# A change to a kernel

A Trainium2 kernel in raw Bass. Each change is traced through the code before it is run; then its result is given, and at the end why.

## The inputs

From the reference program:

~~~python
D_MODEL = 1024
BATCH = 1
SEQ = 256
DEPTH = 1
NORM_EPS = 1e-6
RWKV_HEAD = 64
RWKV_HEADS = D_MODEL // RWKV_HEAD
RWKV_DIM = RWKV_HEADS * RWKV_HEAD
DECAY_LORA = 64
ICLR_LORA = 64
GATE_LORA = 160
GN_EPS = 64e-5
RWKV_SPLIT = (RWKV_DIM, RWKV_DIM, RWKV_DIM, DECAY_LORA, ICLR_LORA, GATE_LORA)
RWKV_COLS = sum(RWKV_SPLIT)
NSA_HEAD = 64
NSA_HEADS = D_MODEL // NSA_HEAD
NSA_GROUPS = 4
NSA_HPG = NSA_HEADS // NSA_GROUPS
NSA_KV = NSA_GROUPS * NSA_HEAD
CMP_BLOCK = 32
CMP_STRIDE = 16
CMP_HIDDEN = 128
SLC_BLOCK = 64
N_SELECT = 16
WINDOW = 512
Q_BLOCK = 128
NSA_SPLIT = (NSA_HEADS * NSA_HEAD,) + (NSA_KV,) * 6 + (3 * NSA_HEADS,)
NSA_COLS = sum(NSA_SPLIT)
GATE_COLS = 2 * D_MODEL
IN_COLS = RWKV_COLS + NSA_COLS + GATE_COLS
D_FF = ((8 * D_MODEL // 3 + 255) // 256) * 256
CONV_W = 3
NEG_INF = -1e30
TINY = 1e-30
FORCE = 1e9
DEPTH_2 = 2
BLOCK = 128
EPS = 1e-6
HEAD_DIM = 64
SB_HEADS = 8
SW_HEADS = 8
SW_KV_HEADS = 2
SW_GROUP = SW_HEADS // SW_KV_HEADS
def setup_inputs(seed=0):
    out = dict(first_inputs(seed))
    for name, value in second_inputs(seed + 1).items():
        if name != "x":
            out[name + "_2"] = value
    return out
def setup_inputs(seed=0):
    import zlib
    import numpy as np
    out = dict(_drawn_inputs(seed))
    spreads = {}
    factors = {'rwkv_ln_b': 3.568,
     'cmp_pos_k': 8.0,
     'ffn_conv_b': 3.046,
     'attn_norm_2': 6.861,
     'ffn_norm_2': 4.414,
     'even_sinks_2': 8.0,
     'mla_q_norm_2': 8.0,
     'mla_kv_norm_2': 8.0,
     'final_norm_2': 2.842}
    for name, (base, spread) in spreads.items():
        noise = np.random.default_rng([zlib.crc32(name.encode()), seed]).standard_normal(out[name].shape)
        drawn = base * np.exp(spread * noise) if base else spread * noise
        out[name] = __import__('jax').numpy.asarray(drawn.astype(out[name].dtype))
    for name, factor in factors.items():
        out[name] = (out[name] * factor).astype(out[name].dtype)
    return out
~~~

## The kernel

This version passes the check below. Parts that the changes do not touch are left out, as marked.

~~~python
from contextlib import ExitStack
import math
import numpy as np
import concourse.bass as bass
from concourse import mybir
F32 = mybir.dt.float32
F32R = mybir.dt.float32r
I32 = mybir.dt.int32
ALU = mybir.AluOpType
ACT = mybir.ActivationFunctionType
AX = mybir.AxisListType.X
P = 128
S = 256
D = 1024
KT = D // P
NB = S // P
HD = 64
H = D // HD
PAIRS = H // 2
CH = 64
NC = S // CH
GROUPS = 4
HPG = H // GROUPS
# ... lines 24 to 26 left out
Q_RANK, KV_RANK, ROPE = 384, 256, 32
# ... lines 28 to 35 left out
SCALE = HD ** -0.5
MLA_SCALE = (HD + ROPE) ** -0.5
KEYS = P + S
PLAN = [("lora", 1), ("rwkv", 16), ("nsa_q", 4), ("nsa_k", 4), ("nsa_v", 2), ("cmp", 2),
# ... lines 40 to 44 left out
U = {}
N_UNITS = 0
for _name, _n in PLAN:
    U[_name] = N_UNITS
    N_UNITS += _n
CONST = [("ident", 128), ("headsum", 128), ("ones", 128), ("chunk", 256), ("tri", 128),
         ("dist", KEYS), ("causal", KEYS), ("strict", KEYS), ("nstrict", KEYS),
         ("cmpbias", GROUPS * 8 * N_CMP), ("slope", H), ("rope", 3),
# ... lines 53 to 69 left out
AUX = 512 + 16
(MU_R, MU_K, MU_V, W0, A0, K_K, K_A, R_K, LN_W, LN_B) = range(512, 522)
def build(nc, ins, out):
    weights, aux_d, const_d, small_d, rows_d, swbias_d, x_d, pos_d = ins
    with ExitStack() as ctx:
# ... lines 75 to 78 left out
        ps = [ctx.enter_context(nc.psum_tensor(f"ps{i}", [P, 512], F32)) for i in range(8)]
# ... lines 80 to 110 left out
        top = [0]
        def carve(*shape):
            n = int(np.prod(shape))
            a = arena[:, top[0]:top[0] + n]
            top[0] += n
            assert top[0] <= ARENA, top[0]
            if len(shape) == 1:
                return a
            names = "abcd"[:len(shape)]
            pat = f"p ({' '.join(names)}) -> p {' '.join(names)}"
            return a.rearrange(pat, **{k: v for k, v in zip(names, shape)})
# ... lines 122 to 139 left out
        first_top = top[0]
        def flat(t):
            return t.rearrange("p a b -> p (a b)")
        def feature_rows(t):
            return t.rearrange("p (k t) -> p k t", k=KT)
# ... lines 145 to 161 stand in the diff
        BK = carve(NC, 2, CH)
        AR = carve(NC, 2, CH)
        LR = [carve(2, NC, 2 * CH).rearrange("p h c (w t) -> p h c w t", w=2) for _ in range(2)]
        GR = [carve(NC, 2, CH) for _ in range(2)]
        SUV = [carve(NC, 2, CH) for _ in range(2)]
        BKT = [carve(NC, 2, CH) for _ in range(2)]
        Wc = [carve(NC, 2) for _ in range(2)]
        Rs = carve(CH)
        Sw = carve(2, CH)
        PQ0 = carve(2, NC, CH)
        PQ = [carve(2, NC, CH) for _ in range(2)]
        Zp = [carve(NC, CH) for _ in range(2)]
        Zf = [carve(NC, CH) for _ in range(2)]
        y_f, yc = pT[:, 0, 0:S], pT[:, 1, 0:S]
        yq, yn = sc[:, 0, 0:S], sc[:, 1, 0:S]
        top[0] = first_top
        qT = carve(H, S)
        kcT, vcT, ksT, kwT = (carve(GROUPS, S) for _ in range(4))
        v_sw = carve(NB, 512)
        blk = [carve(16, GROUPS * N_CMP), carve(16, GROUPS * N_CMP)]
        hid = [carve(GROUPS * N_CMP) for _ in range(2)]
# ... lines 183 to 190 left out
        assert top[0] == LATE, top[0]
# ... lines 192 to 194 left out
        top[0] = 4 * UNIT + 2 * (KT + FT) * S
# ... lines 196 to 198 left out
        top[0] = 4 * UNIT + 2 * KT * S
# ... lines 200 to 204 left out
        beta = [carve(KEYS) for _ in range(2)]
        rest = [carve(KEYS) for _ in range(2)]
        left = [carve(KEYS + 2) for _ in range(2)]
        top[0] = 4 * UNIT + 2 * KT * S
        qm, kmT = carve(H, S), carve(H, S)
# ... lines 210 to 216 left out
        unit_done = sem("unit_done")
# ... lines 218 to 226 left out
        def arrived(e, u, i=0, step=RING):
            assert step == RING
# ... lines 229 to 257 left out
        ev_lo, ev_hi, blk_ready, gelu_arg, gelu_tanh, hid_ready, kv_mm = map(sem, (
            "ev_lo", "ev_hi", "blk_ready", "gelu_arg", "gelu_tanh", "hid_ready", "kv_mm"))
# ... lines 260 to 274 left out
        ONE = U["cmp"] - 1
        def one_unit(m):
            return m + 1 if m < ONE else m + 3
        def one_hi(m):
            if m >= ONE:
# ... lines 280 to 283 left out
        def by_pool(m):
            return ONE + 2 <= m < ONE + 10
# ... lines 286 to 323 left out
        def _(sp):
# ... lines 325 to 342 left out
        def _(pe):
# ... lines 344 to 354 left out
            def transposes(src):
                pe.wait_ge(xn_ready, n_norm.setdefault("pe", 0) + 1)
                n_norm["pe"] += 1
                for k in range(KT):
                    for b in range(NB):
                        m = pe.transpose(ps[4 + k // 2][:, (k % 2) * S + b * P:(k % 2) * S + b * P + P],
                                         src[:, b, k * P:(k + 1) * P], ident)
# ... lines 362 to 375 left out
            def mixer_dense():
                for n in range(8):
# ... lines 378 to 381 left out
                    for tile in range(2):
                        yield from one_tile(ps[6 + n % 2][:, tile * S:(tile + 1) * S], ONE + n, tile,
                                            (g_hi, g_lo) if n < 4 else (oa_hi, oa_lo))
# ... lines 385 to 389 left out
            def one_tile(dst, m, tile, rhs):
                if tile == 0:
                    one_ready(m)
                w = one_pair(m, KT)
                for k in range(KT):
                    for a, b in ((0, 0), (0, 1), (1, 0)):
                        mm = pe.matmul(dst, w[a][:, k, tile * P:(tile + 1) * P], rhs[b][:, k, :],
                                       start=k == 0 and a == b, stop=k == KT - 1 and a == 1)
                    if k == KT - 1 and tile:
                        mm.then_inc(unit_done, 1)
                    if k % 2:
                        yield
            def one_f_unit(bank, m, rhs):
                for tile in range(2):
                    for _ in one_tile(bank[:, tile * S:(tile + 1) * S], m, tile, rhs):
                        pass
            def attention(insts, n0, fill=iter(()), rate=(0, 0)):
                N = len(insts)
                for s in range(N + 2):
                    if s < N:
                        q, keys, _ = insts[s]
# ... lines 411 to 415 left out
                    for _ in range(rate[s % 2]):
                        next(fill, None)
# ... lines 418 to 479 left out
            def out_rows(name, p0):
                w = [t[:].rearrange("p s (k c) -> p s k c", k=2) for t in (w_hi, w_lo)]
                for kt in range(KT):
                    for b in range(NB):
                        for hf in range(2):
# ... lines 485 to 495 left out
                            yield
                pe.drain().then_inc(unit_done, 1)
            def heads_pipeline(t0, scores, bank_free, p_ready_of, values, fill):
                for s in range(H + 3):
                    t = t0 + s
                    if s < H:
# ... lines 502 to 504 left out
                    if s >= 6:
                        next(fill, None)
                    if 2 <= s < H + 2:
# ... lines 508 to 514 left out
                    if s >= 6:
                        next(fill, None)
# ... lines 517 to 526 left out
                for _ in fill:
                    pass
# ... lines 529 to 563 left out
            def rwkv_dense(m):
                for tile in range(4):
                    if tile == 0:
                        after(pe, zs_ready, m)
                    if tile == 2:
# ... lines 569 to 578 stand in the diff
                pe.matmul(ps[2][:, S:2 * S], aux[:, m, 128:256], lora[:, 0, :], start=True, stop=True).then_inc(lr_mm, 1)
            def center(n):
                pe.wait_ge(y_out, n + 1)
                after(pe, lora_out, min(n + 4, PAIRS))
                pe.matmul(ps[2][:, 0:S], const("center"), y_f, start=True, stop=True).then_inc(center_mm, 1)
# ... lines 584 to 586 left out
            def token_sums(dst, src):
                for b in range(NB):
                    mm = pe.matmul(dst[:, 2 * b:2 * b + 2], src[:, b * P:(b + 1) * P], headsum[:, 0:P:HD],
# ... lines 590 to 600 left out
            def gate_key(m):
# ... lines 602 to 604 left out
                pe.matmul(ps[2][:, 0:S], aux[:, m, 256:384], lora[:, 1, :], start=True, stop=False)
                pe.matmul(ps[2][:, 0:S], aux[:, m, 384:512], lora[:, 2, :], start=False, stop=True)
# ... lines 607 to 619 left out
            def grams(m):
# ... lines 621 to 623 left out
                cols = [slice(c * CH, (c + 1) * CH) for c in range(NC)]
# ... lines 625 to 640 left out
                for c in range(NC):
                    pe.transpose(ps[1][:, c * P:(c + 1) * P], v_pad[:, c * CH:c * CH + P], ident)
# ... lines 643 to 645 left out
            def power_level(m, lvl):
                src = PQ0 if lvl == 0 else PQ[(lvl - 1) % 2]
                p_, q_ = src[:, 0], src[:, 1]
# ... lines 649 to 658 left out
                cols = [slice(c * CH, (c + 1) * CH) for c in range(NC)]
# ... lines 660 to 697 left out
            def scan_r(n, c):
# ... lines 699 to 710 left out
                for hh in range(2):
                    pe.matmul(ps[3][hh * HD:(hh + 1) * HD, c * CH:(c + 1) * CH], SUV[d][:, c, hh, :],
# ... lines 713 to 719 left out
            def scan_state(n, c):
# ... lines 721 to 727 left out
                for hh in range(2):
                    mm = pe.matmul(ps[3][hh * HD:(hh + 1) * HD, c * CH:(c + 1) * CH], SUV[d][:, c, hh, :],
                                   GR[d][:, c, hh, :], start=False, stop=True)
                if c == NC - 1:
# ... lines 732 to 738 stand in the diff
                    if slot == 0 and front:
                        low_rank(n + 2)
                    if slot == 1 and past:
                        center(n - 1)
                    if slot == 3 and past:
                        variance(n - 1)
                    if slot == 0:
                        next(fill, None)
# ... lines 747 to 752 left out
                    if slot == 9 and front:
                        bonus_sum(n + 2)
                    next(fill, None)
                    if slot == 5:
# ... lines 757 to 764 stand in the diff
                pass
            pe.wait_ge(lora_ready, 1)
            pe.wait_ge(aux_in, 16)
            low_rank(0)
            fill = rwkv_dense(1)
            for _ in range(8):
                next(fill)
            gate_key(0)
            for _ in range(4):
                next(fill)
            bonus_sum(0)
            for _ in range(2):
                next(fill)
            grams(0)
            for _ in fill:
# ... lines 780 to 794 stand in the diff
                w = one_pair(ONE - 2 + n, 4)
                for b in range(NB):
                    m = split_product(ps[2 + b][:], [([t[:, 4 * n + k, b * P:(b + 1) * P] for t in g],
                                                      [t[:, k, :] for t in w]) for k in range(4)],
# ... lines 799 to 816 left out
            for g in range(GROUPS):
                if g >= 1:
                    pe.wait_ge(c_arg, g)
                for b in range(NB):
                    for hh in range(HPG):
                        c = (b * HPG + hh) * N_CMP
                        m = pe.matmul(ps[0][:, c:c + N_CMP], qT[0:HD, HPG * g + hh, b * P:(b + 1) * P],
                                      kcmp[0:HD, g * N_CMP:(g + 1) * N_CMP], start=True, stop=True)
                m.then_inc(c_mm, 1)
                for _ in range(2):
                    next(dense)
# ... lines 828 to 832 left out
                for _ in range(2):
                    next(dense)
# ... lines 835 to 839 left out
            attention([(qT[0:HD, HPG * g + hh, :], (lambda lo, hi, g=g, k=(ksT, kwT)[br]: k[0:HD, g, lo:hi]),
                        (lambda kt, g=g, br=br: v_sw.rearrange("p b (w g d) -> p b w g d", w=2, g=GROUPS)[:, kt, br, g, :]))
                       for g in range(GROUPS) for hh in range(HPG) for br in range(2)], NSA0, dense, (2, 1))
            for _ in dense:
                pass
# ... lines 845 to 847 left out
            late = ONE + 8
            for m in range(4):
                if m >= 2:
                    pe.wait_ge(m_ready, m - 1)
                one_f_unit(ps[m % 2], late + m, (g_hi, g_lo))
# ... lines 853 to 935 left out
            for h in range(H):
# ... lines 937 to 978 left out
            heads_pipeline(H, mla_scores, lambda h: pe.wait_ge(a_max, SW_HEADS + h + 1),
# ... lines 980 to 985 left out
        def _(act):
            def square_rows(src):
                act.drain()
                for b in range(NB):
                    m = act.activation(xn[:, b, :], src[:, b, :], ACT.Square, accum_out=stat[:, b:b + 1])
                m.then_inc(sq_ready, 1)
                act.drain()
                act.activation(stat[:, 2:4], stat[:, 0:2], ACT.Sqrt, bias=stat[:, 7:8],
                               scale=1.0 / D).then_inc(root_ready, 1)
            def evacuate_even(dst, gain):
                n = n_norm.setdefault("act", 0)
                n_norm["act"] += 1
                for q in (0, 2):
                    act.wait_ge(tr_ready, 4 * n + q + 1)
                    for k in (2 * q, 2 * q + 1):
                        src = ps[4 + q][:, (k % 2) * S:(k % 2 + 1) * S]
                        if gain is None:
                            act.activation(dst[:, k, :], src, ACT.Copy)
                        else:
                            act.activation(dst[:, k, :], src, ACT.Copy, scale=gain[:, k:k + 1])
            def high_half(m, first):
                u = one_unit(m)
                if first:
                    arrived(act, u)
                    if m not in (0, 1, 3, ONE, ONE + 1):
                        act.wait_ge(unit_done, one_unit(m - 2) + 1)
                rows = slice(WH, UNIT) if first else slice(0, WH)
                act.activation(one_hi(m)[:, rows], ring[:, u % RING, rows],
                               ACT.Copy).then_inc(one_hi_p if first else one_hi_d, 1)
            def split_one(m):
                high_half(m, True)
                high_half(m, False)
            def take_mixer(n):
                act.wait_ge(unit_done, U["gate_b"] + n + 1)
                dst, f = (gbT, ACT.Tanh) if n < 4 else (mT, ACT.Copy)
                act.activation(dst[:, 2 * (n % 4):2 * (n % 4) + 2, :].rearrange("p a t -> p (a t)"), ps[6 + n % 2][:], f,
                               scale=0.5 if n < 4 else 1.0).then_inc(gb_done, 1)
                if n != 1:
                    split_one(ONE + 2 + n)
# ... lines 1025 to 1032 left out
            def square_post(n_post):
                for q in range(4):
                    act.wait_ge(rows_mm, 4 * n_post + q + 1)
                    act.activation(xn[:, q // 2, (q % 2) * 512:(q % 2 + 1) * 512], ps[4 + q][:], ACT.Square,
                                   scale=1.0 / 32, accum_out=stat[:, 8 + q:9 + q]).then_inc(post_sq, 1)
            def square_x(r):
                for q in range(4):
                    act.wait_ge(x_ready, 4 * r + q + 1)
                    act.activation(xn[:, q // 2, (q % 2) * 512:(q % 2 + 1) * 512],
                                   x[:, q // 2, (q % 2) * 512:(q % 2 + 1) * 512], ACT.Square,
                                   scale=1.0 / 32, accum_out=stat[:, 12 + q:13 + q]).then_inc(row_sq, 1)
            def boundary(r, u_next, gain, n_post=None):
# ... lines 1045 to 1050 left out
                act.activation(xn[:, 1, 512:D], x[:, 1, 512:D], ACT.Copy,
                               scale=stat[:, 5:6]).then_inc(xn_act, 1)
                act.wait_ge(unit_done, u_next)
                for q in range(4):
                    act.wait_ge(xT_mm, 4 * r + q + 1)
                    for k in (2 * q, 2 * q + 1):
                        m = act.activation(h_hi[:, k, :], ps[q][:, (k % 2) * S:(k % 2 + 1) * S],
                                           ACT.Copy, scale=gain[:, k:k + 1])
# ... lines 1059 to 1080 left out
            def softmax_scale(t, j):
                act.wait_ge(a_rec, t + 1)
                act.activation(probs[j][:, 0:P], probs[j][:, 0:P], ACT.Copy, scale=am[:, j, 10:11])
                act.activation(probs[j][:, P:KEYS], probs[j][:, P:KEYS], ACT.Copy,
                               scale=am[:, j, 11:12]).then_inc(a_p, 1)
# ... lines 1086 to 1104 left out
            def ffn_conv(u0):
# ... lines 1106 to 1108 left out
                def body(j, i):
                    act.wait_ge(ff_act, 4 + 4 * i + j - 1)
                    for a in range(2):
                        p = conv_p[:, 4 * i + j, 4 * a:4 * a + 4]
                        ins = act.activation(uc[j % 2][:, a, :], ps[j % 4][:, a * S:(a + 1) * S], ACT.Identity,
                                             scale=p[:, 2:3], bias=p[:, 3:4])
# ... lines 1115 to 1127 left out
            act.activation(flat(g_hi), flat(hT[:]), ACT.Copy).then_inc(g_hi_ready, 1)
            split_one(0)
# ... lines 1130 to 1134 left out
            act.activation(gates.rearrange("p b c -> p (b c)"), ps[2][:, 0:96], ACT.Tanh,
                           scale=0.5).then_inc(gates_tanh, 1)
            split_one(1)
            act.wait_ge(lora_mix, 1)
            act.activation(lora[0:64, 0, :], lora[0:64, 0, :], ACT.Tanh)
            act.activation(lora[:, 1:3, :], lora[:, 1:3, :], ACT.Tanh, scale=0.5).then_inc(lora_tanh, 1)
# ... lines 1141 to 1147 left out
            def take_vg(m):
                act.wait_ge(unit_done, U["rwkv"] + 2 * m + 2)
                act.activation(zs[:, 2, 1:S + 1], ps[0][:, 0:S], ACT.Copy)
                act.activation(gaT[:, m, :], ps[0][:, S:2 * S], ACT.Tanh, scale=0.5).then_inc(zs_ready, 1)
            def low_rank(m):
                act.wait_ge(lr_mm, m + 1)
                act.activation(th_w, ps[2][:, 0:S], ACT.Tanh, scale=0.5, bias=half[:, m, 0:1])
                act.activation(th_a, ps[2][:, S:2 * S], ACT.Tanh, scale=0.5, bias=half[:, m, 1:2]).then_inc(lora_out, 1)
            def decays(m):
                act.wait_ge(cum_ready, m + 1)
                after(act, rows_ready, m)
                act.activation(e1, cum, ACT.Exp)
                act.activation(e2, cum, ACT.Exp, scale=-1.0)
                act.activation(e3, cum1, ACT.Exp).then_inc(exp_ready, 1)
# ... lines 1162 to 1165 left out
            def rows(m):
# ... lines 1167 to 1170 left out
                act.activation(Wc[d][0:HD, :, 1], e1[HD:P, CH - 1:S:CH], ACT.Copy).then_inc(shift_ready, 1)
# ... lines 1172 to 1188 left out
                act.activation(y_f, ps[3][:, 0:S], ACT.Copy).then_inc(y_out, 1)
            def squares(n):
                act.wait_ge(yc_ready, n + 1)
                act.activation(yq, yc, ACT.Square).then_inc(yq_ready, 1)
# ... lines 1193 to 1202 stand in the diff
                    take_vg(n + 2)
                if n + 3 <= PAIRS:
                    high_half(2 * n + 7, True)
                if front:
# ... lines 1207 to 1212 left out
                    squares(n - 1)
                if n + 3 <= PAIRS:
                    high_half(2 * n + 7, False)
                if powers:
# ... lines 1217 to 1224 stand in the diff
                    decays(n + 2)
                if n + 3 < PAIRS:
                    take_rk(n + 3)
                if front:
# ... lines 1229 to 1240 stand in the diff
                    take_u(n, 3)
                if n == PAIRS - 2:
                    split_one(2 * PAIRS + 2)
            take_rk(0)
            split_one(2)
            take_vg(0)
            split_one(3)
# ... lines 1248 to 1250 left out
            split_one(4)
            gate_key(0)
            act.wait_ge(pq0_mm, 1)
            for n in range(-1, PAIRS):
                rwkv_phase(n)
# ... lines 1256 to 1271 stand in the diff
            act.activation(v_sw[:, 0, :], ps[2][:], ACT.Copy)
            act.wait_ge(gelu_arg, 1)
            act.activation(xg[:], xg[:], ACT.Tanh, scale=math.sqrt(2 / math.pi)).then_inc(gelu_tanh, 1)
            phase_end(act)
            for g in range(GROUPS):
# ... lines 1277 to 1282 left out
            split_one(ONE + 3)
# ... lines 1284 to 1291 left out
            split_rows_of_heads(g_hi)
            phase_end(act)
            for m in range(4):
                split_one(ONE + 10 + m)
# ... lines 1296 to 1298 left out
            for m in range(2):
                split_one(ONE + 14 + m)
# ... lines 1301 to 1303 left out
            for m in range(7):
                act.wait_ge(unit_done, U["even_f"] + m + 1)
                split_unit(U["even_f"], m + 2)
                src = ps[m % 2][0:HD, :].rearrange("p (a t) -> p a t", a=2)
                dst = (qa, qa, ka, ka, qb, qb, kb)[m]
                if m < 6:
                    act.activation(dst[0:HD, 4 * (m % 2):4 * (m % 2) + 4:2, :], src, ACT.Copy,
                                   scale=1.0 if m in (2, 3) else SCALE).then_inc(e_lo, 1)
                else:
                    act.activation(kb[0:HD, 0, :], src[:, 0, :], ACT.Copy).then_inc(e_lo, 1)
# ... lines 1314 to 1317 left out
            for s in range(H + 3):
                out_weights(U["even_out"], s)
                if s < SB_HEADS:
# ... lines 1321 to 1324 left out
                    act.activation(rest[s % 2], ps[s % 2][:, 0:KEYS], ACT.Sigmoid, scale=-1.0).then_inc(a_sig, 1)
                elif s < H:
                    h = s - SB_HEADS
                    softmax_exp(h, s % 3, sink=small("sinks")[:, h:h + 1])
                if SB_HEADS < s <= H:
# ... lines 1330 to 1351 left out
            act.activation(rstd_f[:, 0, :], ps[4][:, 0:S], ACT.Sqrt, bias=stat[:, 7:8], scale=1.0 / Q_RANK)
            act.activation(rstd_f[:, 1, :], ps[4][:, S:2 * S], ACT.Sqrt, bias=stat[:, 7:8],
                           scale=1.0 / KV_RANK).then_inc(m_root, 1)
            act.wait_ge(rope_in, 1)
            act.activation(rope_t, ang, ACT.Sin).then_inc(rope_ready, 1)
            for h in range(H):
                act.wait_ge(m_ev, h + 1)
                act.activation(qm[0:HD, h, :], ps[6 + h % 2][0:HD, 0:S], ACT.Copy, scale=MLA_SCALE).then_inc(q_lo, 1)
            for t in range(8):
                act.wait_ge(m_ev, H + t + 1)
# ... lines 1362 to 1366 left out
            for s in range(H + 3):
                out_weights(U["mla_out"], s)
                if s < H:
                    softmax_exp(SW_HEADS + s, s % 3)
                if 0 < s <= H:
# ... lines 1372 to 1378 left out
        def _(dve):
            def normalise(src):
# ... lines 1381 to 1386 left out
                for b in range(NB):
                    m = dve.tensor_scalar(xn[:, b, :], src[:, b, :], stat[:, 4 + b:5 + b], None, ALU.mult)
                m.then_inc(xn_ready, 1)
            def evacuate_odd(dst, gain):
                n = n_norm["dve"] - 1
                for q in (1, 3):
                    dve.wait_ge(tr_ready, 4 * n + q + 1)
                    for k in (2 * q, 2 * q + 1):
                        src = ps[4 + q][:, (k % 2) * S:(k % 2 + 1) * S]
                        if gain is None:
                            dve.tensor_copy(dst[:, k, :], src)
                        else:
                            dve.tensor_scalar(dst[:, k, :], src, gain[:, k:k + 1], None, ALU.mult)
            def attention(N, n0, finish, sink=None, middle=None):
                for s in range(N + 2):
                    if s < N:
# ... lines 1403 to 1406 left out
                        else:
                            dve.wait_ge(b_staged, n0 + s // 2 + 1)
                            dve.sem_inc(apart, 1)
                            for a, b in ((0, P), (P, KEYS)):
                                dve.tensor_tensor_reduce(out=sc[:, j, a:b], in0=ps[j][:, a:b],
                                                         in1=b_st[:, s // 2 % 2, a:b],
                                                         scale=1.0, scalar=-3e38, op0=ALU.add, op1=ALU.max,
# ... lines 1414 to 1484 left out
            def split_one(m):
                low_half(m, True)
                low_half(m, False)
# ... lines 1488 to 1498 left out
            def softmax_max(j, bank, first_bias, second_bias, sink=None):
                for a, b, bias in ((0, P, first_bias), (P, KEYS, second_bias)):
                    dve.tensor_tensor_reduce(out=probs[j][:, a:b], in0=bank[:, a:b], in1=bias, scale=1.0,
# ... lines 1502 to 1561 left out
            dve.memset(v_pad, 0.0)
# ... lines 1563 to 1569 left out
            dve.tensor_tensor(flat(g_lo), flat(hT[:]), flat(g_hi).bitcast(F32), ALU.subtract).then_inc(g_lo_ready, 1)
            split_one(0)
# ... lines 1572 to 1583 left out
            dve.tensor_scalar(half, aux[:, :, W0:A0 + 1], 0.5, None, ALU.mult)
            dve.drain().then_inc(lora_ready, 1)
            split_one(1)
            def chunks(a):
                return a.rearrange("p (c t) -> p c t", c=NC)
            def front(m):
                def col(c):
                    return aux[:, m, c:c + 1]
# ... lines 1592 to 1595 left out
                for t, (dst, mu) in enumerate(((r_f, MU_R), (k_f, MU_K), (v_pad[:, CH:CH + S], MU_V))):
                    ins = dve.scalar_tensor_tensor(dst, dz[:, t, :], col(mu), zs[:, t, 1:S + 1], ALU.mult, ALU.add)
                ins.then_inc(mixed, 1)
                yield
# ... lines 1600 to 1603 left out
                yield
# ... lines 1605 to 1612 left out
                yield
# ... lines 1614 to 1616 left out
                yield
# ... lines 1618 to 1620 left out
                dve.tensor_tensor(BK[:, :, 1, :], chunks(km), chunks(e2), ALU.mult)
                dve.tensor_tensor(AR[:, :, 1, :], chunks(r_f), chunks(e1), ALU.mult)
                yield
                dve.wait_ge(rk_mm, m + 1)
                dve.tensor_tensor(oaT[:, m, :], ps[2][:, 0:S], v_pad[:, CH:CH + S], ALU.mult)
                dve.tensor_tensor(kk, kk, ps[2][:, S:2 * S], ALU.mult).then_inc(bonus_ready, 1)
                yield
                dve.drain()
                dve.scalar_tensor_tensor(AR[:, :, 0, :], chunks(kk), -1.0, chunks(e3), ALU.mult, ALU.mult)
                dve.tensor_tensor(kk2, kk, th_a, ALU.mult)
                dve.drain()
                dve.tensor_tensor(BK[:, :, 0, :], chunks(kk2), chunks(e2), ALU.mult).then_inc(bkar_ready, 1)
            def masks(m):
# ... lines 1634 to 1636 left out
                for i, bank in ((0, 6), (1, 2)):
                    ins = dve.tensor_tensor(PQ0[:, i], ps[bank][:, 0:S].rearrange("p (c t) -> p c t", c=NC),
                                            pq[:, i * CH:(i + 1) * CH].unsqueeze(1).broadcast_to((P, NC, CH)), ALU.mult)
                ins.then_inc(pq0_ready, 1)
                dve.wait_ge(gram_mm, m + 1)
                for hh in range(2):
                    G = ps[4 + hh][:].rearrange("p (c w t) -> p c w t", c=NC, w=2)
                    dve.tensor_tensor(GR[d][:, :, hh, :], G[:, :, 1, :],
                                      tri[:, CH:P].unsqueeze(1).broadcast_to((P, NC, CH)), ALU.mult)
                    ins = dve.tensor_tensor(LR[d][HD:P, hh, :, 0, :], G[HD:P, :, 0, :],
                                            tri[HD:P, 0:CH].unsqueeze(1).broadcast_to((HD, NC, CH)), ALU.mult)
                ins.then_inc(mask_done, 1)
            def first_z(m):
                dve.tensor_tensor(Zp[0], PQ0[:, 0], const("ident2").unsqueeze(1).broadcast_to((P, NC, CH)),
# ... lines 1651 to 1665 left out
            def take_state(n, c):
                d = n % 2
                dve.wait_ge(ds_mm, 3 * n + c + 1)
                for hh in range(2):
                    src, w = ps[7][0:HD, hh * HD:(hh + 1) * HD], Wc[d][0:HD, c, hh:hh + 1]
                    if c == 0:
                        ins = dve.tensor_scalar(SUV[d][0:HD, 1, hh, :], src, w, None, ALU.mult)
                    else:
                        ins = dve.scalar_tensor_tensor(SUV[d][0:HD, c + 1, hh, :], src, w, Sw[0:HD, hh, :],
# ... lines 1675 to 1681 left out
            def centered(n):
                after(dve, pair_done, n)
                dve.wait_ge(center_mm, n + 1)
                dve.tensor_copy(yc, ps[2][:, 0:S]).then_inc(yc_ready, 1)
# ... lines 1686 to 1691 stand in the diff
                if powers:
# ... lines 1693 to 1698 stand in the diff
                next(steps, None)
                if n + 3 <= PAIRS:
                    low_half(2 * n + 7, True)
                if past:
                    centered(n - 1)
                next(steps, None)
# ... lines 1705 to 1710 left out
                next(steps, None)
                if n + 3 <= PAIRS:
                    low_half(2 * n + 7, False)
                if powers:
# ... lines 1715 to 1723 stand in the diff
                if n + 3 < PAIRS:
                    low_half(2 * n + 8, True)
                if past:
                    take_variance(n - 1)
                if scan:
# ... lines 1729 to 1736 stand in the diff
                for _ in steps:
                    pass
                if powers:
                    add_z(n + 1, 5)
                if n == PAIRS - 2:
                    split_one(2 * PAIRS + 2)
            steps = front(0)
            for m in (2, 3, 4):
                next(steps)
                split_one(m)
            for _ in steps:
                pass
# ... lines 1749 to 1768 stand in the diff
                t = (kcT, vcT)[w_][0:HD].rearrange("p g (a l) -> p l g a", l=16)
                for par in range(2):
                    for late in range(2):
                        pos = cmp_pos[0:HD, w_, 16 * late + par:16 * late + 16:2]
# ... lines 1773 to 1780 left out
            split_one(ONE)
# ... lines 1782 to 1802 left out
            for g in range(GROUPS):
# ... lines 1804 to 1813 left out
                if g == 0:
                    split_one(ONE + 1)
# ... lines 1816 to 1845 left out
            attention(2 * H, NSA0, finish)
            dve.drain().then_inc(xn_ready, 1)
            n_norm["dve"] += 1
            split_rows_of_heads(g_hi, g_lo)
# ... lines 1850 to 1853 left out
            for m in range(4):
# ... lines 1855 to 1859 left out
                split_one(ONE + 10 + m)
# ... lines 1861 to 1863 left out
            for m in range(2):
                split_one(ONE + 14 + m)
# ... lines 1866 to 1870 left out
            for m in range(7):
                split_unit(U["even_f"], "even", m + 2)
                dve.wait_ge(unit_done, U["even_f"] + m + 1)
                src = ps[m % 2][HD:P, :].rearrange("p (a t) -> p a t", a=2)
                dst = (qa, qa, ka, ka, qb, qb, kb)[m]
                if m < 6:
                    dve.tensor_scalar(dst[0:HD, 4 * (m % 2) + 1:4 * (m % 2) + 4:2, :], src,
                                      1.0 if m in (2, 3) else SCALE, None, ALU.mult).then_inc(e_hi, 1)
                else:
                    dve.tensor_copy(kb[0:HD, 1, :], src[:, 0, :]).then_inc(e_hi, 1)
# ... lines 1881 to 1886 left out
            for s in range(H + 3):
# ... lines 1888 to 1899 left out
                elif s < H:
# ... lines 1901 to 1907 left out
                if SB_HEADS < s <= H:
                    softmax_sum(s - 1 - SB_HEADS, (s - 1) % 3, sink=True)
                if SB_HEADS + 2 <= s < H + 2:
# ... lines 1911 to 1954 left out
            def rotate(dst, src, table):
                dve.tensor_tensor(rt[HD:HD + ROPE, 0, :], src[HD:HD + ROPE], table[HD:HD + ROPE], ALU.mult)
                dve.tensor_tensor(rt[HD:HD + ROPE, 1, :], src[HD + ROPE:P], table[HD + ROPE:P], ALU.mult)
# ... lines 1958 to 1960 left out
            for h in range(H):
# ... lines 1962 to 1964 left out
            for t in range(8):
                dve.wait_ge(m_ev, H + t + 1)
# ... lines 1967 to 1971 left out
            for s in range(H + 3):
                if s < H:
                    dve.wait_ge(a_scores, H + s + 1)
                    softmax_max(s % 3, ps[s % 2], const("causal")[:, 0:P], const("causal")[:, P:KEYS])
                if 0 < s <= H:
                    softmax_sum(SW_HEADS + s - 1, (s - 1) % 3)
                if 2 <= s < H + 2:
                    take_pT(H + s - 2, s % 2)
# ... lines 1980 to 1993 left out
        def _(pool):
# ... lines 1995 to 2031 left out
            def split_one(m):
                for rows, signal in ((slice(WH, UNIT), one_hi_p), (slice(0, WH), one_hi_d)):
                    pool.wait_ge(signal, m + 1)
                    pool.sem_inc(apart, 1)
                    lo = pool.tensor_tensor(one_lo(m)[:, rows], ring[:, one_unit(m) % RING, rows],
                                            one_hi(m)[:, rows].bitcast(F32), ALU.subtract)
                lo.then_inc(one_lo_e, 1)
            pool.drain().then_inc(act_split, 2)
            pool.drain().then_inc(b_staged, HEAD0)
            pool.dma_start(aux, aux_d).then_inc(aux_in, 16)
            phase_end(pool)
            pool.wait_ge(aux_in, 16)
            def rows(m):
# ... lines 2045 to 2048 left out
                pool.tensor_copy(Wc[d][0:HD, :, 0], e1[0:HD, CH - 1:S:CH])
# ... lines 2050 to 2069 left out
            def finish_pair(n):
                pool.wait_ge(yn_ready, n + 1)
                pool.sem_inc(apart, 1)
                pool.tensor_scalar(yn, yn, aux[:, n, LN_W:LN_W + 1], aux[:, n, LN_B:LN_B + 1], ALU.mult, ALU.add)
# ... lines 2074 to 2098 left out
            split_one(ONE + 2)
# ... lines 2100 to 2103 left out
            for h in range(H):
# ... lines 2105 to 2108 left out
                for n in due.get(h, ()):
                    split_one(ONE + 2 + n)
            for h in range(H, H + 2):
                for n in due.get(h, ()):
                    split_one(ONE + 2 + n)
# ... lines 2114 to 2135 left out
            for h in range(H):
# ... lines 2137 to 2145 left out
def _constants():
# ... lines 2147 to 2153 left out
    put("chunk", (np.arange(S) % CH != 0)[None, :])
    s = p[:, None] % CH
    put("tri", np.concatenate([s < np.arange(CH)[None, :], s <= np.arange(CH)[None, :]], 1))
    put("center", np.eye(P) - (p[:, None] // HD == p[None, :] // HD) / HD)
    put("pq", np.concatenate([s < np.arange(CH)[None, :], s > np.arange(CH)[None, :]], 1))
    put("ident2", s == np.arange(CH)[None, :])
# ... lines 2160 to 2164 left out
    slopes = np.exp2(-8.0 * np.arange(1, H + 1) / H)
# ... lines 2166 to 2171 left out
    half = ROPE // 2
# ... lines 2173 to 2185 left out
def _layout(v):
# ... lines 2187 to 2231 left out
    half = ROPE // 2
# ... lines 2233 to 2248 left out
    aux = np.zeros((P, PAIRS, AUX), np.float32)
# ... lines 2250 to 2300 left out
~~~

## The check

Each version is built for the chip and then run in the instruction-level simulator with its race detector on. The run must end, and the outputs must be finite and agree with the reference within bounds. A version can fail by a data race, a semaphore race, a deadlock, NaN or inf, wrong values, a read of memory that it has not written, or a refusal by the build. The simulator fills memory that was never written with NaN and refuses most reads of bytes that still belong to an earlier tile.

## Change 1, to the kernel above

~~~diff
--- before.py
+++ after.py
@@ -145,17 +145,19 @@
         g_hi, g_lo = oT_r[:], xn_r[:]
         oa_hi, oa_lo = hT_r[:], feature_rows(early_r[:, 0, :])
         w_early = [early_r[:, 2, :], flat(hT_r[:]), early_r[:, 3, :]]
-        aux = carve(PAIRS, AUX)
-        half = carve(PAIRS, 2)
         lz = carve(3, S + 1)
         lora = carve(3, S)
         zs = carve(3, S + 1)
         dz = lz[:, :, 0:S]
         r_f, k_f = carve(S), carve(S)
-        v_pad = carve(CH + S)
         th_w, th_a = carve(S), carve(S)
         ld, cum, cum1 = carve(S), carve(S), carve(S)
-        e1, e2, e3 = carve(S), carve(S), carve(S)
+        e2, e3 = carve(S), carve(S)
+        assert top[0] - first_top >= H * S
+        e1 = carve(S)
+        aux = carve(PAIRS, AUX)
+        half = carve(PAIRS, 2)
+        v_pad = carve(CH + S)
         kk, kk2, km, rk = carve(S), carve(S), carve(S), carve(S)
         rn, rv = carve(2, 2), carve(2, 2)
         rn_wide, rv_wide = carve(2, 2, HD), carve(2, 2, HD)
@@ -569,10 +571,14 @@
                         pe.wait_ge(zrk_ready, m + 1)
                     yield from one_tile(ps[0][:, (tile % 2) * S:(tile % 2 + 1) * S], 2 * m + tile // 2, tile % 2,
                                         (g_hi, g_lo))
-            def first_queries():
+            def queries():
                 pe.wait_ge(zs_ready, PAIRS)
-                for tile in range(2):
-                    yield from one_tile(ps[0][:, tile * S:(tile + 1) * S], 2 * PAIRS, tile, (g_hi, g_lo))
+                for m in range(4):
+                    if m:
+                        pe.wait_ge(ev_lo, m)
+                        pe.wait_ge(ev_hi, m)
+                    for tile in range(2):
+                        yield from one_tile(ps[0][:, tile * S:(tile + 1) * S], 2 * PAIRS + m, tile, (g_hi, g_lo))
             def low_rank(m):
                 after(pe, pq0_ready, m)
                 pe.matmul(ps[2][:, 0:S], aux[:, m, 0:128], lora[:, 0, :], start=True, stop=True)
@@ -732,7 +738,7 @@
                     mm.then_inc(y_mm, 1)
             def rwkv_phase(n):
                 scan, powers, front, past = n >= 0, n + 1 < PAIRS, n + 2 < PAIRS, n >= 1
-                fill = rwkv_dense(n + 3) if n + 3 < PAIRS else first_queries() if n == PAIRS - 2 else iter(())
+                fill = rwkv_dense(n + 3) if n + 3 < PAIRS else q_fill if n >= PAIRS - 2 else iter(())
                 for slot in range(12):
                     if scan:
                         (scan_r, scan_u, scan_state)[slot % 3](n, slot // 3)
@@ -757,8 +763,10 @@
                         next(fill, None)
                 if front:
                     grams(n + 2)
-                for _ in fill:
-                    pass
+                if n < PAIRS - 2:
+                    for _ in fill:
+                        pass
+            q_fill = queries()
             pe.wait_ge(lora_free, 2)
             pe.wait_ge(g_lo_ready, 1)
             for _ in rwkv_dense(0):
@@ -780,15 +788,20 @@
                 pass
             for n in range(-1, PAIRS):
                 rwkv_phase(n)
+            next(q_fill, None)
             center(PAIRS - 1)
+            for _ in range(2):
+                next(q_fill, None)
             variance(PAIRS - 1)
+            for _ in q_fill:
+                pass
             spread_variance(PAIRS - 1)
             phase_end(pe)
             g = (g_hi, g_lo)
-            one_f_unit(ps[1], 2 * PAIRS + 1, g)
-            for m in range(2, 8):
-                pe.wait_ge(ev_lo, m - 1)
-                pe.wait_ge(ev_hi, m - 1)
+            for m in range(4, 8):
+                if m >= 6:
+                    pe.wait_ge(ev_lo, m - 1)
+                    pe.wait_ge(ev_hi, m - 1)
                 one_f_unit(ps[m % 2], 2 * PAIRS + m, g)
             for n in range(2):
                 one_ready(ONE - 2 + n)
@@ -1193,10 +1206,16 @@
             def take_variance(n):
                 act.wait_ge(var_mm, n + 1)
                 act.activation(rv.rearrange("p b h -> p (b h)"), ps[2][:, 0:4], ACT.Copy).then_inc(var_out, 1)
+            def take_query(m):
+                act.wait_ge(unit_done, U["nsa_q"] + m + 1)
+                act.activation(qT[0:HD, 4 * m:4 * m + 4:2, :], ps[0][0:HD, :].rearrange("p (a t) -> p a t", a=2),
+                               ACT.Copy, scale=SCALE).then_inc(ev_lo, 1)
             def rwkv_phase(n):
                 scan, powers, front, past = n >= 0, n + 1 < PAIRS, n + 2 < PAIRS, n >= 1
                 if past:
                     take_y(n - 1)
+                if n == PAIRS - 1:
+                    take_query(1)
                 if powers:
                     rows(n + 1)
                 if front:
@@ -1217,8 +1236,12 @@
                     take_powers(n + 1, 1)
                 if past:
                     take_variance(n - 1)
+                if n == PAIRS - 1:
+                    high_half(2 * PAIRS + 3, True)
                 if scan:
                     take_u(n, 1)
+                if n == PAIRS - 1:
+                    high_half(2 * PAIRS + 3, False)
                 if powers:
                     take_powers(n + 1, 2)
                 if front:
@@ -1229,12 +1252,17 @@
                     gate_key(n + 2)
                 if n + 3 < PAIRS:
                     high_half(2 * n + 8, True)
+                if n == PAIRS - 2:
+                    take_query(0)
                 if powers:
                     take_powers(n + 1, 3)
                 if n + 3 < PAIRS:
                     high_half(2 * n + 8, False)
                 if scan:
                     take_u(n, 2)
+                if n == PAIRS - 1:
+                    take_query(2)
+                    split_one(2 * PAIRS + 4)
                 if powers:
                     take_powers(n + 1, 4)
                 if scan:
@@ -1256,16 +1284,14 @@
             take_y(PAIRS - 1)
             squares(PAIRS - 1)
             take_variance(PAIRS - 1)
+            take_query(3)
+            split_one(2 * PAIRS + 5)
             phase_end(act)
-            for m in range(8):
+            for m in range(4, 8):
                 act.wait_ge(unit_done, U["nsa_q"] + m + 1)
                 src = ps[m % 2][0:HD, :].rearrange("p (a t) -> p a t", a=2)
-                if m < 4:
-                    act.activation(qT[0:HD, 4 * m:4 * m + 4:2, :], src, ACT.Copy, scale=SCALE).then_inc(ev_lo, 1)
-                else:
-                    act.activation((kcT, vcT, ksT, kwT)[m - 4][0:HD, 0:4:2, :], src, ACT.Copy).then_inc(ev_lo, 1)
-                if m >= 1:
-                    split_one(2 * PAIRS + 2 + m)
+                act.activation((kcT, vcT, ksT, kwT)[m - 4][0:HD, 0:4:2, :], src, ACT.Copy).then_inc(ev_lo, 1)
+                split_one(2 * PAIRS + 2 + m)
             split_one(ONE)
             split_one(ONE + 1)
             act.wait_ge(unit_done, U["nsa_v"] + 2)
@@ -1686,6 +1712,10 @@
             def take_variance(n):
                 dve.wait_ge(vb_mm, n + 1)
                 dve.tensor_tensor(yn, yc, ps[2][:, 0:S], ALU.mult).then_inc(yn_ready, 1)
+            def take_query(m):
+                dve.wait_ge(unit_done, U["nsa_q"] + m + 1)
+                dve.tensor_scalar(qT[0:HD, 4 * m + 1:4 * m + 4:2, :], ps[0][HD:P, :].rearrange("p (a t) -> p a t", a=2),
+                                  SCALE, None, ALU.mult).then_inc(ev_hi, 1)
             def rwkv_phase(n):
                 scan, powers, past = n >= 0, n + 1 < PAIRS, n >= 1
                 steps = front(n + 2) if n + 2 < PAIRS else iter(())
@@ -1693,6 +1723,8 @@
                     masks(n + 1)
                 if scan:
                     take_r(n, 0)
+                if n == PAIRS - 1:
+                    take_query(1)
                 dve.drain()
                 if powers:
                     first_z(n + 1)
@@ -1715,9 +1747,13 @@
                     add_z(n + 1, 2)
                 if scan:
                     take_state(n, 1)
+                if n == PAIRS - 1:
+                    split_one(2 * PAIRS + 3)
                 next(steps, None)
                 if scan:
                     take_r(n, 2)
+                if n == PAIRS - 2:
+                    take_query(0)
                 next(steps, None)
                 if powers:
                     add_z(n + 1, 3)
@@ -1729,8 +1765,12 @@
                     take_state(n, 2)
                 if n + 3 < PAIRS:
                     low_half(2 * n + 8, False)
+                if n == PAIRS - 1:
+                    take_query(2)
                 if scan:
                     take_r(n, 3)
+                if n == PAIRS - 1:
+                    split_one(2 * PAIRS + 4)
                 if powers:
                     add_z(n + 1, 4)
                 next(steps, None)
@@ -1749,20 +1789,17 @@
             for n in range(-1, PAIRS):
                 rwkv_phase(n)
             centered(PAIRS - 1)
+            take_query(3)
             take_variance(PAIRS - 1)
+            split_one(2 * PAIRS + 5)
             phase_end(dve)
             dve.memset(Vblk, 0.0)
             dve.memset(cp_, 0.0)
-            for m in range(8):
-                if m >= 2:
-                    split_one(2 * PAIRS + 1 + m)
+            for m in range(4, 8):
                 dve.wait_ge(unit_done, U["nsa_q"] + m + 1)
                 src = ps[m % 2][HD:P, :].rearrange("p (a t) -> p a t", a=2)
-                if m < 4:
-                    dve.tensor_scalar(qT[0:HD, 4 * m + 1:4 * m + 4:2, :], src, SCALE, None, ALU.mult).then_inc(ev_hi, 1)
-                else:
-                    dve.tensor_copy((kcT, vcT, ksT, kwT)[m - 4][0:HD, 1:4:2, :], src).then_inc(ev_hi, 1)
-            split_one(ONE - 1)
+                dve.tensor_copy((kcT, vcT, ksT, kwT)[m - 4][0:HD, 1:4:2, :], src).then_inc(ev_hi, 1)
+                split_one(2 * PAIRS + 2 + m)
             dve.drain()
             dve.wait_ge(ev_lo, 6)
             for w_ in range(2):
~~~

### Trace

**Step 1, the hunks in order.**
1. Arena: `aux`, `half`, `v_pad` and `e1` move behind `e3`, and an assert demands at least H*S columns before them.
2. PE: `first_queries` (one unit) becomes `queries` (four units in `ps[0]`, with waits on `ev_lo` and `ev_hi`).
3. PE phase: one shared `q_fill` serves n = 6 and 7 and is not drained there.
4. PE tail: pulls sit around `center(7)` and `variance(7)`; the later loop covers m = 4..7.
5. ACT: `take_query` 0..3, splits of one-units 19, 20, 21, and the tail loop 4..7.
6. DVE: the same on the odd heads.

**Step 2, the layout.** Columns from `first_top`: `lz` 0-770, `lora` 771-1538, `zs` 1539-2309, `r_f`/`k_f` 2310-2821, `th_w`/`th_a` 2822-3333, `ld`/`cum`/`cum1` 3334-4101, `e2`/`e3` 4102-4613. Then come `e1` 4614-4869, `aux` 4870-9093, `half` to 9109 and `v_pad`. The assert sees 4614 >= 4096. The total is unchanged, so `BK` and everything after it keep their addresses. `qT` = carve(16, 256) covers 0-4095: `lz` through most of `cum1`, and none of `e1`, `aux`, `v_pad`. Offsets are whole fp32 words.

**Step 3, are the bytes under `qT` dead when query 0 is taken?** Query m covers columns 1024m to 1024m+1023, partitions 0:64. Query 0 lands on `lz` and `lora` in phase 6. `front(n + 2)` last runs as `front(7)` in phase 5, as do `low_rank(7)`, `gate_key(7)` and `decays(7)`. `take_vg(n + 2)` ends in phase 5 and `take_rk(n + 3)` in phase 4. Phase 6 still runs `rows(7)`, which reads `e1` (`Wc[d][0:HD, :, 0], e1[0:HD, ...]`); `e1` lies outside. `finish_pair` reads `aux`, also outside. The unseen lines of `rows` and `grams` cannot be checked.

Is the order real across engines? ACT writes heads 0 and 2 over `lz`, which DVE read in `front(7)`. That generator ends with `.then_inc(bkar_ready, 1)`, and it reads `dz` before that, with drains between. PE's `grams(7)` closes phase 5 and consumes `BK`/`AR`; its waits stand in omitted lines. The query matmuls follow on PE, and the Trainium skill (TensorE page) states that matmuls complete in program order. ACT waits `unit_done, U["nsa_q"] + 1` from those matmuls. PE's own reads of `lora` precede the same increment. The chain holds on the printed lines.

**Step 4, counting the pulls.** One tile yields at k = 1, 3, 5, 7, so a unit takes 8 pulls and its `unit_done` increment comes before the eighth yield. A phase pulls once extra at slot 0, once per slot, and once extra at slot 5: 14, if the six omitted lines contain none.
Phase 6: slot 0 has pulls 1-2, slot 4 pull 6, slot 5 pulls 7-8 (unit 0 done), slot 6 pull 9. Pull 9 first executes `pe.wait_ge(ev_lo, 1)` and `ev_hi, 1`.

Can PE stop at slot 6 for ever? DVE reaches `take_query(0)` after `take_r(6, 2)`, which needs `scan_r(6, 2)`, issued at the head of slot 6, before the pull. Before that come `take_state(6, 1)` (slot 5) and `add_z(7, 2)`. ACT reaches it after `take_u(6, 1)` (slot 4) and `take_powers(7, 2)`. The slot of power level 2 is in left-out lines. DVE's order places `add_z(7, 2)` before the slot-5 state and `add_z(7, 3)` after the slot-6 `take_r`, which fits level 2 being issued by then. No printed line shows a cycle.

**Step 5, phase 7.** Phase 6 leaves off at pull 14. Slot 0 takes pulls 15 and 16, finishing unit 1. Pull 17 at the end of slot 1 waits for `ev` 2. ACT runs `take_y(6)`, then `take_query(1)`; DVE runs `take_r(7, 0)`, then `take_query(1)`. Their inputs are the end of phase 6, `scan_r(7, 0)` and pull 16, all issued earlier. `center(6)` in slot 1 needs `y_out` from `take_y(6)`, which stands before the query.
Pulls 17-24 run through slot 7, finishing unit 2. Pull 25 in slot 8 waits for `ev` 3. ACT's `take_query(2)` follows `take_u(7, 2)` (slot 7); DVE's follows `take_state(7, 2)`, fed at the head of slot 8. Placing it after `take_r(7, 3)` would have closed a cycle, but it stands before.
Pulls 25-28 use slots 8-11. Pull 29 precedes `center(7)`, 30-31 follow it, and the final loop reaches 32 after `variance(7)`.

**Step 6, the tail.** ACT: `take_y(7)`, `squares(7)`, `take_variance(7)`, `take_query(3)`. DVE: `centered(7)`, `take_query(3)`, `take_variance(7)`. Unit 3 ends after `variance(7)`, which needs `yq_ready`; that needs `yc_ready` from `centered(7)`, already before the DVE query. `spread_variance` comes after the fill, and DVE's `vb_mm` wait comes after its query. No circle.

**Step 7, weights for each unit.** One-units 16 and 17 are split in phases 4 and 5 (`2 * n + 8`, `2 * n + 7`), 18 at the end of phase 6. Unit 19: ACT's `high_half(19, True)` waits `unit_done` 19, met by pull 16; `high_half(19, False)` follows `take_u(7, 1)`, and DVE splits it after `take_state(7, 1)`, ahead of pull 25 in slot 8. Unit 20 needs 18 finished: both engines have just passed `take_query(2)`. Unit 21 needs 19 finished: both have passed `take_query(3)`. The loop then splits 22, 23, 24, 25 for m = 4..7, and ONE = 26, so `split_one(ONE)` continues without a gap. The old DVE `split_one(ONE - 1)` is covered by m = 7. Each index is split once per engine, in rising order, so counted signals stay aligned.

**Step 8, PSUM reuse and counts.** `ps[0]` is first taken over after `zs_ready` 8; units 1-3 wait for both evacuations. Unit 4 in `ps[0]` and unit 5 in `ps[1]` have no `ev` wait, yet both `take_query(3)` calls stand before `phase_end`. The body of `phase_end` is left out; its role as a barrier is supported by `kcT`, which covers `aux` bytes, being written right after it. m = 6 waits 5 and m = 7 waits 6, right for two banks. Each `ev` semaphore totals 8 increments, and `dve.wait_ge(ev_lo, 6)` still means six units.
ACT reads `ps[0][0:HD]` and DVE `ps[0][HD:P]`: different quadrants, and the Trainium skill (PSUM page) allows those together. Both write fp32 SBUF, on disjoint heads (even and odd).

**Step 9, `g_hi` and `g_lo` in phases 6 and 7.** The removed code read them for units 1-7 after `phase_end`, so no writer intervenes earlier. Moving reads forward adds no hazard.

**Step 10, weighing.** No fault is found. The riskiest access is ACT's and DVE's early write of `qT` over `lz` and `lora`, closed by the `unit_done` wait behind PE's last use and by `e1`, `aux` and `v_pad` lying outside. The remaining doubt is a deadlock at slot 6 through omitted power-level lines, or an unseen reader of the overlapped bytes. The forecast is that the version passes.

Verdict before the run: it passes the check (chance of passing: 80 in 100).

### Result

The version passed the check. It also gave the right result on a Trainium2 chip.

## Why change 1 passed

A near version deadlocked:

~~~text
DeadlockException: Deadlock detected!
simulate(): machine quiescent with 15 timeline(s) still parked — deadlock:
  Core 0: DVE waits for PE, PE waits for DVE.
  The program has branches, so an instruction said to be still to come may never run.
  Core 0: DVE is stuck at I-11172 (TensorCopy, kernel.py:1691): r_mm (Sem161) is 31 and must be >= 32. PE I-3040 (Matmult, kernel.py:7
~~~

From that version to this one:

~~~diff
--- before.py
+++ after.py
@@ -1766,8 +1766,9 @@
                 if n + 3 < PAIRS:
                     low_half(2 * n + 8, False)
+                if n == PAIRS - 1:
+                    take_query(2)
                 if scan:
                     take_r(n, 3)
                 if n == PAIRS - 1:
-                    take_query(2)
                     split_one(2 * PAIRS + 4)
                 if powers:
~~~

The tightest place is where PE's query matmuls meet DVE's evacuations in phase 7. `queries()` executes `pe.wait_ge(ev_hi, m)` before unit m reuses `ps[0]`. With 14 pulls already made in phase 6, if the left-out lines of the slot loop hold none, the pull that starts unit 3 is pull 25, in slot 8 of phase 7, and it waits for `ev_hi` 3. Slot 9's `scan_r(7, 3)` comes later on the same in-order PE stream. DVE's `take_query(2)` supplies that third increment, and in this version it stands before `take_r(n, 3)`. The work ahead of it, up to `take_state(7, 2)`, is fed by slot 8's `scan_state`, which PE issues before pull 25.

In the near version `take_query(2)` stood after `take_r(n, 3)`. The message has DVE at a wait with `r_mm` at 31 and needing 32, which is 4*7 + 3 + 1: the result of `scan_r(7, 3)`. PE waits for DVE, likely at `ev_hi` 3; the printed message breaks off before naming that semaphore. Each engine then stands in front of the instruction the other needs. The rule, from code and message: an evacuation must precede, in its engine's order, any wait on PE work issued after PE's wait for that evacuation.

The other risk is `qT` over live bytes. `e1`, `aux` and `v_pad` start at column 4614 or later, beyond `qT`'s 4096.

The trace in hindsight. Step 5 decided it: it put pull 25 in slot 8 and said of DVE's `take_query(2)` that "Placing it after `take_r(7, 3)` would have closed a cycle". The near run confirms that DVE and PE form such a cycle, at `r_mm` 31. Step 10 ranked the `qT` overlap as the riskiest access, although the near run shows the interleaving to be at least as tight. Steps 3, 4 and 8 leaned on left-out lines: the waits of `grams` and the body of `rows`, the slots of the power levels and possible extra pulls, and the body of `phase_end`. The simulator pass settles these doubts for the simulated program; the correct chip result is separate evidence for the run made there.

To carry over. When matmuls that wait for an evacuation are interleaved into a pipelined phase, count the generator's pulls to find the slot where PE waits, and check that each evacuating engine reaches its evacuation before any wait on PE work from a later slot.
